# A change to a kernel

A Trainium2 kernel in raw Bass. Each change is traced through the code before it is run; then its result is given, and at the end why.

## The inputs

From the reference program:

~~~python
D_MODEL = 1024
BATCH = 1
SEQ = 128
DEPTH = 2
DEC_BATCH = 1
DEC_SEQ = 256
PAST_LEN = 128
GRID_W = 64
D_CONV = 512
CONV_K = 31
N_HEADS = 8
QK_NOPE = 64
QK_ROPE = 32
QK_DIM = QK_NOPE + QK_ROPE
V_DIM = 64
Q_LORA = 256
KV_LORA = 128
N_GROUPS = 4
EXPERTS_PER_GROUP = 4
N_EXPERTS = N_GROUPS * EXPERTS_PER_GROUP
TOP_K_IN_GROUP = 2
D_EXPERT = 256
ROPE_BASE = 10000.0
Q_BLOCK = 128
EPS = 1e-6
IN_W = 2 * D_CONV + Q_LORA + KV_LORA + QK_ROPE + 2 * D_MODEL
kernel_name = 'hybrid_conv_mla_hmoe_diffusion_step'
~~~

The reference program's inputs, by name, type and shape:

~~~text
x_prompt: float32 [1, 128, 1024]
x_sample: float32 [1, 256, 1024]
cache_ckv: float32 [1, 2, 128, 128]
cache_krope: float32 [1, 2, 128, 32]
c: float32 [1, 1024]
c_ctx: float32 [1024]
w_ada: float32 [2, 1024, 6144]
b_ada: float32 [2, 6144]
norm1: float32 [2, 1024]
w_in: float32 [2, 1024, 3488]
q_lora_norm: float32 [2, 256]
w_uq: float32 [2, 256, 768]
kv_lora_norm: float32 [2, 128]
w_ukv: float32 [2, 128, 1024]
q_norm: float32 [2, 96]
k_norm: float32 [2, 96]
w_o: float32 [2, 512, 1024]
conv_dw: float32 [2, 31, 512]
conv_dw_b: float32 [2, 512]
conv_ln_g: float32 [2, 512]
conv_ln_b: float32 [2, 512]
w_pw2: float32 [2, 512, 1024]
w_out: float32 [2, 1024, 1024]
norm2: float32 [2, 1024]
w_group: float32 [2, 1024, 4]
b_group: float32 [2, 4]
w_expert: float32 [2, 1024, 16]
b_expert: float32 [2, 16]
w1: float32 [2, 16, 1024, 256]
w3: float32 [2, 16, 1024, 256]
w2: float32 [2, 16, 256, 1024]
~~~

## The kernel

This version passes the check below. Parts that the changes do not touch are left out, as marked.

~~~python
from contextlib import ExitStack
import numpy as np
import concourse.bass as bass
from concourse import mybir
F32 = mybir.dt.float32
I32 = mybir.dt.int32
F32R = mybir.dt.float32r
ALU = mybir.AluOpType
ACT = mybir.ActivationFunctionType
AX_X = mybir.AxisListType.X
P = 128
LAYERS = 2
D = 1024
KD = D // P
# ... lines 15 to 20 left out
DC = 512
# ... lines 22 to 28 left out
LAT_W = QL + KVL + ROPE
SMALL = 296
GROUPS, EPG = 4, 4
# ... lines 32 to 51 left out
def pre_stream(l):
# ... lines 53 to 65 left out
        for c in range(KC):
            out += [("glu", c), next(ada)]
        out += [("uq", 0), ("ukv", 0)]
    for c in range(KD):
        out += [("gate", c)] + [next(ada) for _ in range(GATE_ADAS[l][c])]
    nxt = iter(range(ADA_FIRST))
    for name in ("wo", "pw2"):
        for c in range(2):
            out += [(name, c), ("next", next(nxt))]
    for c in range(4):
        out.append(("wout", c))
        out += [("next", next(nxt)) for _ in range(NEXT_WOUT[c])]
    assert not list(nxt)
    return out
PRE = [[e for e in pre_stream(l) if l < LAYERS - 1 or e[0] != "next"] for l in range(LAYERS)]
PRE_AT = [{e: n for n, e in enumerate(units)} for units in PRE]
PRE_UNITS = [len(units) for units in PRE]
PRE_BASE = [sum(PRE_UNITS[:l]) for l in range(LAYERS + 1)]
PAIR = 2
PAIRS = GROUPS // PAIR
PAIR_EXPERTS = PAIR * EPG
PAIR_UNITS = 3 * PAIR_EXPERTS
SPLIT = [e for e in PRE[0] if e[0] in ("lat", "glu", "gate", "wo", "pw2", "wout")]
SPLIT_AT = {e: n for n, e in enumerate(SPLIT)}
PRE_SPLITS = len(SPLIT)
EARLY_SPLITS = SPLIT_AT[("wo", 0)]
MOE_PLACES = 4
def place_of(n):
    if SPLIT_AT[("gate", 0)] <= n < EARLY_SPLITS:
        return (n - SPLIT_AT[("gate", 0)]) % 2
    return (n - EARLY_SPLITS + 2) % 3 if n >= EARLY_SPLITS else n % 3
def pair_stream():
    out = [("up", 0, 0), ("up", 0, 1)]
    for e in range(PAIR_EXPERTS - 1):
        out += [("up", e + 1, 0), ("up", e + 1, 1), ("down", e, 0)]
    return out + [("down", PAIR_EXPERTS - 1, 0)]
STREAM = pair_stream()
STREAM_AT = {e: n for n, e in enumerate(STREAM)}
_FIELDS = [("b_ada", 48), ("norm1", KD), ("norm2", KD), ("dw", KC * TAPS), ("dw_b", KC), ("ln_g", KC),
           ("ln_b", KC), ("q_lora", QL // P), ("kv_lora", 1), ("q_norm", QK), ("k_norm", QK),
           ("route_b", GROUPS + EXPERTS), ("route_w", KD * (GROUPS + EXPERTS)),
           ("cache_ckv", PAST), ("cache_kr", ROPE)]
FIELD = {}
NPAR = 0
for _n, _w in _FIELDS:
    FIELD[_n] = (NPAR, NPAR + _w)
    NPAR += _w
NR = GROUPS + EXPERTS
C_ID, C_ONE, C_TRI, C_SLOT, C_FOLD, C_ROPE, C_ORD, C_ADA = 0, 128, 256, 384, 512, 544, 544 + 64, 544 + 68
NCONST = C_ADA + 16
CONV_DIAG = 2 * KD - 3
CONV_PARTS = KD
QUAD = 32
QUADS = P // QUAD
CONV_GLU = [0, 8, 8, 10]
CONV_GATES = [12, 6, 6, 6, 6, 6, 6, 9]
BACK_BANKS = (2, 3, 6, 7, 0, 1, 4, 5)
# ... lines 123 to 129 stand in the diff
            out += [("sum", 0), ("sum", 1)]
        out += [("split", 3 * e + 5), ("turn", e)]
        if e == 2:
            out.append(("places", 0))
        out.append(("split", 3 * e + 6))
    out += [("gate", PAIR_EXPERTS - 1), ("split", PAIR_UNITS + 1), ("turn", PAIR_EXPERTS - 1)]
    out += [("gather", 0), ("gather", 1), ("split", PAIR_UNITS + 2), ("sum", 2), ("sum", 3), ("gather", 2),
            ("gather", 3), ("weights", 0)]
    return [(kind, n) for kind, n in out
            if not last or kind not in ("gather", "weights") and not (kind == "split" and n >= PAIR_UNITS)]
def adas_after(l, kind, c):
    n = PRE_AT[l][(kind, c)] + 1
    out = []
    while n < PRE_UNITS[l] and PRE[l][n][0] in ("ada", "next"):
        out.append(PRE[l][n])
        n += 1
    return out
LATT_AFTER = 2
HROW_EARLY = 5
SHIFT_ROWS = 32
SCORES = H * TT
TURN_LAG = 4
WEIGH_LAG = 6
STEPS = SCORES + WEIGH_LAG
PROBS = 7
TURNED = 4
SCORE_BANKS = (0, 1, 2)
TURN_BANKS = (3, 4, ADA_BANK)
WO_AHEAD = {SCORES: 0, SCORES + 2: 1, SCORES + 4: 2, STEPS - 1: 3}
def score_of(i):
    p, t, a = i // (2 * TT), i % (2 * TT) // 2, i % 2
    return 2 * p + a, t
def attention_steps():
    out = []
    for i in range(STEPS):
        if i < SCORES:
            out.append(("scores", i))
        if 0 <= i - TURN_LAG < SCORES:
            out.append(("turn", i - TURN_LAG))
        n = i - WEIGH_LAG
        if n >= 0 and n % 2:
            out.append(("weigh", n // 2))
        if i in WO_AHEAD:
            out.append(("wo", WO_AHEAD[i]))
    return out
def pre_jobs():
    jobs = []
    def add(name, index, taker, bank=None):
        if bank is None:
            bank = add.next
            add.next = (add.next + 1) % add.banks
        jobs.append((name, index, bank, taker))
    add.next, add.banks = 0, ADA_BANK
    add("ss", 0, "act")
    for t in range(TT):
        add("lat", t, "dve", 4 + t)
    for c in range(KC):
        add("glu_a", c, "dve")
# ... lines 188 to 199 left out
    for c in range(KD):
        add("gate", 2 * c, "act")
        add("gate", 2 * c + 1, "act")
# ... lines 203 to 208 left out
    for kind, n in attention_steps():
        if kind == "scores":
            add("s", n, "act", SCORE_BANKS[n % 3])
        elif kind == "turn":
# ... lines 213 to 215 left out
    add.next, add.banks = 0, ADA_BANK
# ... lines 217 to 244 left out
def build(nc, wpre, wmoe, x0, cond, par_in, const_in, x_out, ckv_out, kr_out):
    ctx = ExitStack()
    with ctx:
# ... lines 248 to 281 left out
        exo = v3(place("exo", TT * 5, at=rs_at + 4 * TT * P), TT)
# ... lines 283 to 287 left out
        eps = place("eps", 2)
        counts = place("counts", 2 * LAYERS + 1, I32)
        rounds, before = counts[0:1, 0:LAYERS], counts[0:1, LAYERS:2 * LAYERS + 1]
# ... lines 291 to 384 left out
        ex = v3(sm(TT * 5), TT)
# ... lines 386 to 403 left out
        rms = rt(TT)
# ... lines 405 to 410 left out
        ps = ctx.enter_context(nc.psum_tensor("ps", [P, 8, 512], F32))
# ... lines 412 to 441 left out
        split_used = sem("split_used")
# ... lines 443 to 484 left out
        ex_in = sem("ex_in")
        ex_out = sem("ex_out")
# ... lines 487 to 502 left out
        x_moe = sem("x_moe")
# ... lines 504 to 508 left out
        def value_of(eng, e):
            return e if isinstance(e, int) else eng.snap(e)
# ... lines 511 to 518 left out
        def rounds_before(eng, l):
# ... lines 520 to 522 left out
            return eng.value_load(before[0:1, l:l + 1], min_val=0, max_val=3 * PAIRS * LAYERS)
# ... lines 524 to 558 left out
        def _(sp):
# ... lines 560 to 563 left out
            for l in range(LAYERS):
# ... lines 565 to 589 left out
                for pair in range(1, PAIRS):
# ... lines 591 to 593 left out
                with sp.If(n > 1):
                    with sp.Fori(1, n) as p:
                        with sp.Fori(0, PAIRS) as pair:
                            experts(done + p * PAIRS + pair, pair)
# ... lines 598 to 600 left out
            for c in range(0, KD, 2):
                sp.wait_ge(x_moe, total * KD + (c + 2))
# ... lines 603 to 629 left out
        def _(pe):
# ... lines 631 to 678 left out
            for l in range(LAYERS):
# ... lines 680 to 694 left out
                def split_unit(kind, c, chunks, width=None):
# ... lines 696 to 698 left out
                    hi, lo = (v3(a[place_of(n)][:, 0:used], chunks) for a in (w_hi, w_lo))
                    return lambda a, b: [(hi[:, d, a:b], lo[:, d, a:b]) for d in range(chunks)]
                def pairs(hi, lo, chunks, a, b):
                    return [(hi[:, d, a:b], lo[:, d, a:b]) for d in range(chunks)]
# ... lines 703 to 709 left out
                def ada(entry):
# ... lines 711 to 713 left out
                    if n == first_unit:
# ... lines 715 to 717 left out
                        else:
                            pe.wait_ge(x_moe, done * KD + (BACK_BANKS.index(ADA_BANK) + 1))
# ... lines 720 to 807 left out
                for c in range(KD):
                    w = split_unit("gate", c, KD)
                    for half in range(2):
                        out = begin("gate", 2 * c + half)
                        split_product(out[:, 0:TOK], w(half * P, (half + 1) * P), tokens).then_inc(psum_full, 1)
                    held.append(split_used)
                    for e in adas_after(l, "gate", c):
# ... lines 815 to 858 left out
                def wo_ahead(c):
                    n = SPLIT_AT[("wo", 0)]
                    hi, lo = (v3(a[place_of(n)], 4) for a in (w_hi, w_lo))
# ... lines 862 to 865 left out
                    split_product(begin("wo", c)[:, 0:TOK], [(hi[:, d, a:b], lo[:, d, a:b]) for d in range(3)],
                                  pairs(oT_hi, oT_lo, 3, 0, TOK), stop=False)
                for kind, n in attention_steps():
                    {"scores": scores, "turn": turn_probs, "weigh": weigh, "wo": wo_ahead}[kind](n)
                n = SPLIT_AT[("wo", 0)]
                hi, lo = (v3(a[place_of(n)], 4)[:, 3, :] for a in (w_hi, w_lo))
                wait_taken(pe, l, "oT", 3)
                for c in range(4):
                    a, b = c * P, (c + 1) * P
                    split_product(ps_of("wo", c)[:, 0:TOK], [(hi[:, a:b], lo[:, a:b])], pairs(oT_hi, oT_lo, 4, 0, TOK)[3:],
# ... lines 876 to 967 left out
                n = passes(pe, l)
                wait_taken(pe, l, "rank")
                wait_taken(pe, l, "srow")
                if l < LAYERS - 1:
                    pe.wait_ge(adaT_taken, batches_before(l, "next") + 1)
                settle(pe)
                def gather_weights(i):
                    n = EPG + 1
                    for b in range(PAIR):
                        m = product(ps[:, 7, FE + b * n:FE + (b + 1) * n], [pick[:, t, b * P:(b + 1) * P].bitcast(F32) for t in range(TT)],
                                    [cwr[:, t, :] for t in range(TT)])
                    m.then_inc(cwg_full, 1)
                def place_sums(i):
                    pe.wait_ge(pick_ready, i * PAIR + PAIR)
                    for t in range(TT):
                        m = mm(ps[:, 3, 0:PAIR * P], rms_rows[:, t, :], pick[:, t, :], start=(t == 0), stop=(t == TT - 1))
                        if t == 0:
                            first(m)
                    m.then_inc(ind_full, 1)
                def gather(i, quarter):
                    if quarter >= 2:
                        pe.wait_ge(hg_dve, i * QUARTERS + (quarter - 1))
                    for c in range(2):
                        out = ps[:, 4 + quarter % 2, c * PAIR * P:(c + 1) * PAIR * P]
                        f = 2 * quarter + c
                        for t in range(TT):
                            for part, src in enumerate((hrow_hi, hrow_lo)):
                                mm(out, src[:, t, f * P:(f + 1) * P], pick[:, t, :],
                                   start=(c + t + part == 0), stop=False)
                    if quarter == 0:
                        pe.wait_ge(ind_taken, i + 1)
                    for c in range(2):
                        out = ps[:, 4 + quarter % 2, c * PAIR * P:(c + 1) * PAIR * P]
                        rows = slice(QUAD * quarter, QUAD * (quarter + 1))
                        m = mm(out, srow[rows, c, :], places_sum[rows, :], start=False, stop=(c == 1))
                    m.then_inc(hg_full, 1)
                def pair_round(i, leads, last):
                    mbase = pe.snap(splits_before(pe, l, i) + PRE_SPLITS)
                    nxt = pe.snap(i + 1)
                    ex0 = pe.snap(i * PAIR_EXPERTS)
                    def up(e, half):
                        m = STREAM_AT[("up", e, half)]
                        at = e // EPG * P
                        wait_made(pe, mbase, m)
                        if e == 0:
                            pe.wait_ge(hg_dve, i * QUARTERS + (2 * half + 2))
                        if half == 0:
                            if e < 2:
                                pe.wait_ge(x_moe, i * KD + (BACK_BANKS.index(2 + e) + 1))
                            else:
                                pe.wait_ge(hm_ready, ex0 + (e - 1))
                        hi, lo = v3(w_hi[m % MOE_PLACES], 4), v3(w_lo[m % MOE_PLACES], 4)
                        m = split_product(
                            ps[:, 2 + e % 2, :], [(hg_hi[:, 4 * half + d, at:at + P], hg_lo[:, 4 * half + d, at:at + P])
                                                   for d in range(4)],
                            [(hi[:, d, :], lo[:, d, :]) for d in range(4)], start=(half == 0), stop=(half == 1))
                        if half == 1:
                            m.then_inc(hid_full, 1)
                        held.append(split_used)
                    def turn(e):
                        pe.wait_ge(hm_ready, ex0 + (e + 1))
                        if e == 0:
                            pe.wait_ge(x_moe, i * KD + KD)
                        if e >= 2:
                            pe.wait_ge(hT_taken, ex0 + (e - 1))
                        transposes(ps[:, 6 + e % 2, :], [hm[:, e % 2, b * P:(b + 1) * P] for b in range(2)]
                                   ).then_inc(hT_full, 1)
                    def down(e):
                        m = STREAM_AT[("down", e, 0)]
                        wait_made(pe, mbase, m)
                        pe.wait_ge(hT_taken, ex0 + (e + 1))
                        if e == EPG:
                            pe.wait_ge(y_dve, i * (2 * PAIR) + 2)
                        hi, lo = v3(w_hi[m % MOE_PLACES], 2), v3(w_lo[m % MOE_PLACES], 2)
                        for half in range(2):
                            a, b = half * 512, (half + 1) * 512
                            m = split_product(
                                ps[:, half, :], [(hT_hi[:, e % 2, c, :], hT_lo[e % 2][:, c, :]) for c in range(2)],
                                [(hi[:, c, a:b], lo[:, c, a:b]) for c in range(2)],
                                start=(e % EPG == 0), stop=(e % EPG == EPG - 1))
                        m.then_inc(w2_done, 1)
                        held.append(split_used)
                    def back(c, b):
                        if b == 1 and c in (0, KD // 2):
                            pe.wait_ge(y_dve, i * (2 * PAIR) + (2 + c // (KD // 2) + 1))
                        out = ps[:, BACK_BANKS[c], 0:TOK]
                        first(mm(out, y_hi[b][:, c * P:(c + 1) * P], pickT[b], start=(b == 0), stop=False))
                        m = mm(out, y_lo[b][:, c * P:(c + 1) * P], pickT[b], start=False, stop=(b == PAIR - 1))
                        if b == PAIR - 1:
                            m.then_inc(back_full, 1)
                    up(0, 0)
                    up(0, 1)
                    if leads:
                        pe.wait_ge(cw_ready, pe.snap(i + PAIRS))
                        gather_weights(i)
# ... lines 1063 to 1073 stand in the diff
                            pe.wait_ge(pickT_taken, i * PAIR + PAIR)
                            place_sums(nxt)
                            gather(nxt, 0)
                            gather(nxt, 1)
                        down(e)
                    if not last:
                        gather(nxt, 2)
                        gather(nxt, 3)
                        gather_weights(nxt)
                    pe.wait_ge(pickT_taken, i * PAIR + PAIR)
                    for c in range(BACK_EARLY):
                        back(c, 0)
                    for c in range(BACK_EARLY):
                        back(c, 1)
                    for c in range(BACK_EARLY, KD):
                        bank = BACK_BANKS[c]
                        if not last and bank in (7, 4, 5):
                            if bank == 7:
                                pe.wait_ge(cwg_taken, nxt + 1)
                            else:
                                pe.wait_ge(hg_dve, nxt * QUARTERS + (bank - 1))
                        if c == KD // 2:
                            pe.wait_ge(y_dve, i * (2 * PAIR) + 2 * PAIR)
                        back(c, 0)
                        back(c, 1)
                    assert not held
                with pe.Fori(0, n) as p:
                    i0 = pe.snap(done + p * PAIRS)
                    pe.wait_ge(x_moe, i0 * KD + KD)
                    place_sums(i0)
                    for quarter in range(QUARTERS):
                        gather(i0, quarter)
                    for pair in range(PAIRS):
                        pair_round(pe.snap(i0 + pair) if pair else i0, pair == 0, pair == PAIRS - 1)
        @block.scalar
        def _(act):
            af = nc.scalar.activation
            count = [0]
            def chain(ins):
                count[0] += 1
                ins.then_inc(act_order, 1)
                act.wait_ge(act_order, count[0])
            def rewind():
                if count[0]:
                    act.sem_clear(act_order)
                    count[0] = 0
            act.wait_ge(loaded, 32)
            af(cond_sb[:, :, :], cond_sb[:, :, :], ACT.Silu).then_inc(cond_ready, 1)
            act.wait_ge(set_up, 1)
            for l in range(LAYERS):
                done = rounds_before(act, l)
                base = splits_before(act, l, done)
                base16 = landed16(act, done)
                act.wait_ge(x_loaded, 16)
                def hi(n):
                    make_hi(act, l, base, base16, n)
                def norm():
                    for c in range(KD):
                        act.wait_ge(x_moe, done * KD + (c + 1))
                        af(h[:, c, :], x[:, c, :], ACT.Square).then_inc(sq_ready, 1)
                    if l > 0:
                        hi(0)
                    wait_full(act, l, "ss", 0)
                    af(rs[:, 0:TOK], ps_of("ss", 0)[:, 0:TOK], ACT.Sqrt, bias=eps[:, 0:1],
                       scale=1.0 / D).then_inc(taken["act"], 1)
                    hi(1 if l > 0 else 0)
                    for c in range(KD):
# ... lines 1141 to 1146 left out
                        if l == 0 and c == 3:
                            hi(1)
                norm()
                hi(2)
# ... lines 1151 to 1157 left out
                af(lat_r[:, 0:3], lat_ss[:, 0:3], ACT.Sqrt, bias=eps[:, 0:1], scale=1.0 / QL)
                af(lat_r[:, 3:6], lat_ss[:, 3:6], ACT.Sqrt, bias=eps[:, 0:1], scale=1.0 / KVL).then_inc(lat_rms, 1)
                hi(3)
                hi(4)
                for c in range(KC):
# ... lines 1163 to 1166 left out
                    if c < KC - 1:
                        hi(5 + c)
# ... lines 1169 to 1196 left out
                af(head_r[:, 0:24], head_ss[:, 0:24], ACT.Sqrt, bias=eps[:, 1:2], scale=1.0)
                af(head_r[:, 24:56], head_ss[:, 24:56], ACT.Sqrt, bias=eps[:, 0:1], scale=1.0 / QK).then_inc(head_rooted, 1)
                for c in range(2 * KD):
                    wait_full(act, l, "gate", c)
                    af(gates[:, c, :], ps_of("gate", c)[:, 0:TOK], ACT.Sigmoid).then_inc(taken["act"], 1)
                    if c % 2 and 8 + c // 2 < EARLY_SPLITS:
                        hi(8 + c // 2)
# ... lines 1204 to 1210 left out
                af(rs[:, :], ps_of("var")[:, 0:Z_W], ACT.Sqrt, bias=eps[:, 0:1], scale=1.0 / DC).then_inc(taken["act"], 1)
# ... lines 1212 to 1214 left out
                def soft(i):
# ... lines 1216 to 1220 left out
                    af(probs[i % PROBS][:, 0:n], ps_of("s", i)[:, 0:n], ACT.Exp, bias=row_max[:, i:i + 1],
# ... lines 1222 to 1231 left out
                for i in range(STEPS):
# ... lines 1233 to 1237 left out
                    if i == SCORES // 4:
                        hi(EARLY_SPLITS)
# ... lines 1240 to 1242 left out
                hi(EARLY_SPLITS + 1)
                hi(EARLY_SPLITS + 2)
                act.wait_ge(z_normed, l + 1)
                for c in range(KC):
                    m = af(z[:, c, :], z[:, c, :], ACT.Silu, scale=pf("ln_g")[:, c:c + 1], bias=pf("ln_b")[:, c:c + 1])
# ... lines 1248 to 1251 left out
                hi(EARLY_SPLITS + 3)
                hi(EARLY_SPLITS + 4)
# ... lines 1254 to 1256 left out
                for c in range(KD):
                    act.wait_ge(sum_raw, l * KD + (c + 1))
                    af(h_hi[:, c, :], gates[:, c, :], ACT.Copy).then_inc(sum_hi_done, 1)
                    if c == KD // 2 - 1:
                        hi(EARLY_SPLITS + 5)
                for n in range(EARLY_SPLITS + 6, PRE_SPLITS):
                    hi(n)
# ... lines 1264 to 1266 left out
                for c in range(KD):
# ... lines 1268 to 1270 left out
                    if c == KD - 1:
                        af(rms[:, 0:1], eps[:, 0:1], ACT.Sqrt)
# ... lines 1273 to 1277 left out
                wait_full(act, l, "ss", 1)
                af(rms, ps_of("ss", 1)[:, 0:TT], ACT.Sqrt, bias=eps[:, 0:1], scale=1.0 / D).then_inc(taken["act"], 1)
                for c in range(HROW_EARLY, KD):
                    rows_top(c)
                act.wait_ge(routed, l + 1)
                n = passes(act, l)
                rewind()
                settle(act)
                def gathered(i, quarter):
                    act.wait_ge(hg_full, i * QUARTERS + (quarter + 1))
                    af(hg_hi[:, 2 * quarter:2 * quarter + 2, :], v3(ps[:, 4 + quarter % 2, :], 2), ACT.Copy
                       ).then_inc(hg_hi_done, 1)
                def sums_placed(i):
                    act.wait_ge(ind_full, i + 1)
                    af(places_sum, ps[:, 3, 0:PAIR * P], ACT.Copy).then_inc(ind_taken, 1)
                def make_hi_of(i):
                    mbase = act.snap(splits_before(act, l, i) + PRE_SPLITS)
                    m16 = act.snap(landed16(act, i))
                    def hi(m):
                        act.wait_ge(w_landed[moe_slot(l, m)], m16 + turns_in(l, PRE_UNITS[l] + m))
                        act.wait_ge(split_used, mbase + (m - MOE_PLACES + 1))
                        af(w_hi[m % MOE_PLACES], slot(moe_slot(l, m)), ACT.Copy).then_inc(split_hi, 1)
                    return hi
                def pair_round(i, last):
                    hi = make_hi_of(i)
                    nxt = act.snap(i + 1)
                    ex0 = act.snap(i * PAIR_EXPERTS)
                    def places(_):
                        for b in range(PAIR):
                            act.wait_ge(pickT_full, i * PAIR + (b + 1))
                            af(pickT[b], ps[:, 4 + b, 0:TOK], ACT.Copy).then_inc(pickT_taken, 1)
                    def silu(e):
                        act.wait_ge(hid_full, ex0 + (e + 1))
                        if e == 0:
                            act.wait_ge(cwg_taken, i + 1)
                        if e >= 2:
                            act.wait_ge(hm_ready, ex0 + (e - 1))
                        af(hs[:, e % 2, :], ps[:, 2 + e % 2, 0:FE], ACT.Silu, scale=cwg[:, e // EPG, EPG:EPG + 1]).then_inc(silu_done, 1)
                    def hT(e):
                        act.wait_ge(hT_full, ex0 + (e + 1))
                        if e >= 2:
                            act.wait_ge(w2_done, ex0 + (e - 1))
                        af(hT_hi[:, e % 2, :, :], v3(ps[:, 6 + e % 2, 0:FE], 2), ACT.Copy).then_inc(hT_hi_done, 1)
                    def total(n):
                        b, half = divmod(n, 2)
                        act.wait_ge(w2_done, ex0 + (b + 1) * EPG)
                        af(y_hi[b][:, half * 512:(half + 1) * 512], ps[:, half, :], ACT.Copy).then_inc(y_hi_done, 1)
                    for kind, n in pair_steps(last):
                        if kind == "gather":
                            if n == 0:
                                sums_placed(nxt)
                            gathered(nxt, n)
                        elif kind != "weights":
                            {"split": hi, "places": places, "gate": silu, "turn": hT, "sum": total}[kind](n)
                with act.Fori(0, n) as p:
                    i0 = act.snap(done + p * PAIRS)
                    hi = make_hi_of(i0)
# ... lines 1335 to 1346 stand in the diff
        @block.vector
        def _(dve):
            vt = nc.vector.tensor_tensor
            vs = nc.vector.tensor_scalar
            stt = nc.vector.scalar_tensor_tensor
            copy = nc.vector.tensor_copy
            count = [0]
            def mark(ins):
                count[0] += 1
                ins.then_inc(dve_order, 1)
                return count[0]
            def chain(ins):
                mark(ins)
                dve.wait_ge(dve_order, count[0])
            def rewind():
                dve.wait_ge(dve_order, count[0])
                dve.sem_clear(dve_order)
                count[0] = 0
            mark(nc.vector.memset(eps[:, 0:1], EPS))
            mark(nc.vector.memset(eps[:, 1:2], EPS * QK))
            chain(nc.vector.memset(condp[:, :, :], 0.0))
            nc.vector.memset(before, 0).then_inc(set_up, 1)
            dve.wait_ge(loaded, 32)
            dve.wait_ge(cond_ready, 1)
            copy(condp[:, :, COND_AT:COND_AT + 2], cond_sb[:, :, :]).then_inc(condp_ready, 1)
            mark(vs(oh_r[:, TT, :], const[:, 0:GROUPS], 0.0, None, ALU.mult))
            rewind()
            def ada_copy(batches):
                dve.wait_ge(ada_full, batches)
                copy(ada_rows, ps[:, ADA_BANK, 0:ADA_COLS]).then_inc(ada_taken, 1)
            def ada_finish(batches, out, bias, units):
                dve.wait_ge(adaT_full, batches)
                src = ps[:, ADA_BANK, 0:64].rearrange("p (c u s) -> p c u s", c=2, s=2)[:, :, 0:units, :]
                vt(out.rearrange("p (u c) s -> p c u s", c=2), src,
                   bias.rearrange("p (u c) -> p c u", c=2).unsqueeze(3).broadcast_to([P, 2, units, 2]), ALU.add
                   ).then_inc(adaT_taken, 1)
            def first_finish(b):
                dve.wait_ge(adaT_full, b + 1)
                src = ps[:, ADA_BANK, 0:64].rearrange("p (c u s) -> p c u s", c=2, s=2)[:, :, 0:2, :]
                out = mod[:, 0:2 * ADA_FIRST, :].rearrange("p (k b c) s -> p b c k s", k=2, c=2)[:, b]
                bias = const[:, C_ADA:C_ADA + 2 * ADA_FIRST].rearrange("p (k b c) -> p b c k", k=2, c=2)[:, b]
                vt(out, src, bias.unsqueeze(3).broadcast_to([P, 2, 2, 2]), ALU.add).then_inc(adaT_taken, 1)
            dve.sem_inc(split_lo, 1)
            dve.sem_inc(x_moe, KD)
            for l in range(LAYERS):
                done = rounds_before(dve, l)
                base = splits_before(dve, l, done)
                def add_squares(which, c):
                    dve.wait_ge(sq_ready, l * 2 * KD + (which * KD + c + 1))
                    m = vt(rs[:, 0:TOK], h[:, 0, :] if c == 1 else rs[:, 0:TOK], h[:, c, :], ALU.add)
                    if which == 1 and c == KD - 2:
                        m.then_inc(sums_ready, 1)
                    elif c < KD - 1:
                        chain(m)
                    else:
                        m.then_inc(squares_added, 1)
                for c in range(1, KD):
# ... lines 1404 to 1677 left out
                        m = vs(xa[:, c, a:b], x[:, c, a:b], amp[:, 1, c, st:st + 1], None, ALU.mult)
                    m.then_inc(xa_ready, 1)
                    if c % 2:
                        for n in splits:
                            lo(n)
                            break
                mark(copy(prev[0:1, :], before[0:1, l:l + 1]))
                wait_taken(dve, l, "ss", 1)
                mark(nc.vector.reciprocal(inv, rms))
                mark(nc.vector.reciprocal(cwr[:, :, EPG], rms))
                mark(vs(rms_flat, const[:, 0:TT * P], 0.0, None, ALU.mult))
                dve.wait_ge(dve_order, count[0])
                top = rms_rows.rearrange("p t (j n) -> p t j n", j=QUADS)
                mark(copy(top[:, 0, :, 0:3:2], rms[:, 0:1].unsqueeze(2).broadcast_to([P, QUADS, 2])))
                for t in range(1, TT):
                    mark(copy(top[:, t, :, 3:6:2], rms[:, t:t + 1].unsqueeze(2).broadcast_to([P, QUADS, 2])))
                dve.wait_ge(dve_order, count[0])
                mark(lower(top[:, 0, :, 1], rms[:, 0:1].broadcast_to([P, QUADS]), top[:, 0, :, 0]))
                mark(lower(top[:, 1:TT, :, 4], rms[:, 1:TT].unsqueeze(2).broadcast_to([P, TT - 1, QUADS]), top[:, 1:TT, :, 3]))
                def b4(a):
                    return a.unsqueeze(2).broadcast_to([P, TT, 4])
                def one_hot(dst, src, m):
                    chain(vt(tie, src, b4(m), ALU.is_ge))
                    chain(stt(tie, tie, -8.0, order4.unsqueeze(1).broadcast_to([P, TT, 4]), ALU.mult, ALU.add))
                    chain(nc.vector.tensor_reduce(low, tie, AX_X, ALU.min))
                    return vt(dst, tie, b4(low), ALU.is_equal)
                wait_full(dve, l, "lg")
                src = ps_of("lg")[:, 0:(TT + 2) * NR].rearrange("p (t n) -> p t n", n=NR)
                chain(vt(lshift, src[:, TT:TT + 2, :], pf("route_b").unsqueeze(1).broadcast_to([P, 2, NR]), ALU.add))
                for t in range(TT):
                    m = stt(lg[:, t, :], src[:, t, :], inv[:, t:t + 1], lshift[:, min(t, 1), :], ALU.mult, ALU.add)
                m.then_inc(taken["dve"], 1)
                wait_taken(dve, l, "lg")
                g_lg = lg[:, :, 0:GROUPS]
                chain(nc.vector.tensor_reduce(best, g_lg, AX_X, ALU.max))
                one_hot(oh_r[:, 0:TT, :], g_lg, best).then_inc(onehot_ready, 1)
                for c in range(HROW_EARLY, KD):
                    rows_rest(c)
                dve.wait_ge(onehot_ready, l + 1)
                wait_full(dve, l, "rank")
                rank = ps_of("rank")[:, 0:(TT + 1) * 4].rearrange("p (t n) -> p t n", n=4)
                mark(vt(tie, rank[:, 0:TT, :], oh_g, ALU.mult))
                nc.vector.tensor_reduce(most[:, 0:1], rank[:, TT, :], AX_X, ALU.max).then_inc(taken["dve"], 1)
                dve.wait_ge(dve_order, count[0])
                mark(nc.vector.tensor_reduce(pos, tie, AX_X, ALU.add))
                wait_taken(dve, l, "rank")
                chain(vs(most[:, 1:2], most[:, 0:1], float(P), 1.0, ALU.is_gt, ALU.add))
                chain(stt(most[:, 2:3], most[:, 0:1], float(2 * P), most[:, 1:2], ALU.is_gt, ALU.add))
                mark(copy(rounds[0:1, l:l + 1], most[0:1, 2:3]))
                chain(stt(low[0:1, 0:1], most[0:1, 2:3], float(PAIRS), prev[0:1, :], ALU.mult, ALU.add))
                copy(before[0:1, l + 1:l + 2], low[0:1, 0:1]).then_inc(routed, 1)
                dve.wait_ge(routed, l + 1)
                n = passes(dve, l)
                rewind()
                def make_pick(g):
                    for b in range(PAIR):
                        for t in range(TT):
# ... lines 1735 to 1741 stand in the diff
                        mark(vt(own, lg[:, t, GROUPS:NR].rearrange("p (g e) -> p e g", g=GROUPS),
                                oh_g[:, t, :].unsqueeze(1).broadcast_to([P, EPG, GROUPS]), ALU.mult))
                    dve.wait_ge(dve_order, count[0])
                    chain(nc.vector.tensor_reduce(e_own.rearrange("p t e -> p (t e)"),
# ... lines 1746 to 1751 stand in the diff
                def weigh_experts(i0):
                    chain(one_hot(oh_2, e_rest, m2))
                    dve.wait_ge(ex_out, dve.snap(i0 + PAIRS))
                    mark(nc.vector.tensor_reduce(gw, exo[:, :, 0:4], AX_X, ALU.add))
                    chain(vs(dn, exo[:, :, 4], 1.0, None, ALU.add))
                    chain(vt(dn, dn, gw, ALU.mult))
                    chain(nc.vector.reciprocal(v1, dn))
                    chain(vt(v1, v1, inv, ALU.mult))
                    chain(vt(v2, v1, exo[:, :, 4], ALU.mult))
                    mark(vt(cw, oh_1, b4(v1), ALU.mult))
                    chain(vt(cw2, oh_2, b4(v2), ALU.mult))
                    vt(cwr[:, :, 0:EPG], cw, cw2, ALU.add).then_inc(cw_ready, PAIRS)
                def weighed(i):
                    dve.wait_ge(cwg_full, i + 1)
                    copy(cwg, ps[:, 7, FE:FE + PAIR * (EPG + 1)].rearrange("p (b n) -> p b n", b=PAIR)).then_inc(cwg_taken, 1)
                def gathered(i, quarter):
                    dve.wait_ge(hg_hi_done, i * QUARTERS + (quarter + 1))
                    lower(hg_lo[:, 2 * quarter:2 * quarter + 2, :], v3(ps[:, 4 + quarter % 2, :], 2),
                          hg_hi[:, 2 * quarter:2 * quarter + 2, :]).then_inc(hg_dve, 1)
                def make_lo_of(i):
                    mbase = dve.snap(splits_before(dve, l, i) + PRE_SPLITS)
                    def lo(m):
                        dve.wait_ge(split_hi, mbase + (m + 1))
                        lower(w_lo[m % MOE_PLACES], slot(moe_slot(l, m)), w_hi[m % MOE_PLACES]).then_inc(split_lo, 1)
                    return lo
                def pair_round(i, pair, last):
                    lo = make_lo_of(i)
                    nxt = dve.snap(i + 1)
                    ex0 = dve.snap(i * PAIR_EXPERTS)
                    def gated(e):
                        dve.wait_ge(silu_done, ex0 + (e + 1))
                        if e == 0:
                            dve.wait_ge(cwg_taken, i + 1)
                        if e >= 2:
                            dve.wait_ge(hT_full, ex0 + (e - 1))
                        stt(hm[:, e % 2, :], hs[:, e % 2, :], cwg[:, e // EPG, e % EPG:e % EPG + 1], ps[:, 2 + e % 2, FE:2 * FE],
                            ALU.mult, ALU.mult).then_inc(hm_ready, 1)
                    def hT(e):
                        dve.wait_ge(hT_hi_done, ex0 + (e + 1))
                        lower(hT_lo[e % 2], v3(ps[:, 6 + e % 2, 0:FE], 2), hT_hi[:, e % 2, :, :]
                              ).then_inc(hT_taken, 1)
                    def places(_):
                        if not last:
                            dve.wait_ge(pickT_full, i * PAIR + PAIR)
                            make_pick((pair + 1) * PAIR)
                    def total(n):
                        b, half = divmod(n, 2)
                        dve.wait_ge(y_hi_done, i * (2 * PAIR) + (n + 1))
                        lo512, hi512 = half * 512, (half + 1) * 512
                        lower(y_lo[b][:, lo512:hi512], ps[:, half, :], y_hi[b][:, lo512:hi512]).then_inc(y_dve, 1)
                    for kind, n in pair_steps(last):
                        if kind == "gather":
                            gathered(nxt, n)
                        elif kind == "weights":
                            weighed(nxt)
                        else:
                            {"split": lo, "places": places, "gate": gated, "turn": hT, "sum": total}[kind](n)
                    for c, bank in enumerate(BACK_BANKS):
                        dve.wait_ge(back_full, i * KD + (c + 1))
                        for st, (a, b) in enumerate(((0, CTX), (CTX, TOK))):
                            m = stt(x[:, c, a:b], ps[:, bank, a:b], mod[:, 40 + c, st:st + 1], x[:, c, a:b],
                                    ALU.mult, ALU.add)
                        m.then_inc(x_moe, 1)
                    dve.wait_ge(x_moe, i * KD + 2 * KD)
# ... lines 1816 to 1826 stand in the diff
                    weigh_experts(i0)
                    lo(2)
                    weighed(i0)
                    for pair in range(PAIRS):
                        pair_round(dve.snap(i0 + pair) if pair else i0, pair, pair == PAIRS - 1)
                    chain(vs(pos, pos, -float(P), None, ALU.add))
                    rewind()
def _fold(w, cols):
    kk, n = w.shape
    return w.reshape(kk // P, P, n // cols, cols).transpose(2, 1, 0, 3).reshape(n // cols, P, kk // P * cols)
def _unit(a):
    out = np.zeros((P, UNIT), np.float32)
    out[:, :a.shape[1]] = a
    return out[None]
def _pre_units(w, l):
    w_in = w["w_in"][l]
    i0, i3 = 2 * DC, 2 * DC + LAT_W
    glu = w_in[:, :i0].reshape(D, 2, KC, P).transpose(0, 2, 1, 3).reshape(D, i0)
    latent = _fold(w_in[:, i0:i3], LAT_W).reshape(P, 2, 4 * LAT_W)
    ukv = w["w_ukv"][l].reshape(KVL, H, NOPE + VD)
    ukv = np.concatenate([ukv[:, :, :NOPE].reshape(KVL, -1), ukv[:, :, NOPE:].reshape(KVL, -1)], axis=1)
    by = {"lat": np.concatenate([_unit(latent[:, n]) for n in range(2)]), "glu": _fold(glu, 256),
          "gate": _fold(w_in[:, i3:], 256), "uq": _unit(_fold(w["w_uq"][l], H * QK)[0]), "ukv": _unit(ukv),
          "pw2": _fold(w["w_pw2"][l], 512), "wo": _fold(w["w_o"][l], 512), "wout": _fold(w["w_out"][l], 256),
          "ada": _fold(w["w_ada"][l], ADA_COLS), "first": _fold(w["w_ada"][l], ADA_COLS), "next": _fold(w["w_ada"][(l + 1) % LAYERS], ADA_COLS)}
    return np.stack([by[kind][n] for kind, n in PRE[l]])
def _moe_units(w, l):
    w13 = np.concatenate([w["w1"][l], w["w3"][l]], axis=2)
    up = w13.reshape(EXPERTS, 2, 4, P, 2 * FE).transpose(0, 1, 3, 2, 4).reshape(EXPERTS, 2, P, UNIT)
    down = w["w2"][l].reshape(EXPERTS, 2, P, D).transpose(0, 2, 1, 3).reshape(EXPERTS, P, UNIT)
    return np.stack([np.stack([up[pair * PAIR_EXPERTS + e, half] if kind == "up" else down[pair * PAIR_EXPERTS + e]
                               for kind, e, half in STREAM]) for pair in range(PAIRS)])
def _columns(a):
    return a.reshape(-1, P).T
def _params(w, l):
    row = lambda a: np.broadcast_to(a.reshape(1, -1), (P, a.size))
    route = np.concatenate([w["w_group"][l], w["w_expert"][l]], axis=1)
    parts = {
        "b_ada": np.concatenate([_columns(w["b_ada"][l])[:, 16:], _columns(w["b_ada"][(l + 1) % LAYERS])[:, :16]], axis=1),
        "norm1": _columns(w["norm1"][l]), "norm2": _columns(w["norm2"][l]),
        "dw": w["conv_dw"][l].reshape(TAPS, KC, P).transpose(2, 1, 0).reshape(P, -1),
        "dw_b": _columns(w["conv_dw_b"][l]), "ln_g": _columns(w["conv_ln_g"][l]), "ln_b": _columns(w["conv_ln_b"][l]),
        "q_lora": _columns(w["q_lora_norm"][l]), "kv_lora": _columns(w["kv_lora_norm"][l]),
        "q_norm": row(w["q_norm"][l]), "k_norm": row(w["k_norm"][l]),
        "route_b": row(np.concatenate([w["b_group"][l], w["b_expert"][l]])),
        "route_w": route.reshape(KD, P, NR).transpose(1, 0, 2).reshape(P, -1),
        "cache_ckv": w["cache_ckv"][0, l].T, "cache_kr": w["cache_krope"][0, l],
    }
    return np.concatenate([parts[n] for n, _ in _FIELDS], axis=1)
def _constants():
    c = np.zeros((P, C_ADA), np.float32)
    c[:, C_ID:C_ID + P] = np.eye(P)
    c[:, C_ONE:C_ONE + P] = 1.0
    c[:, C_TRI:C_TRI + P] = np.triu(np.ones((P, P)), 1)
    c[:, C_SLOT:C_SLOT + P] = np.arange(P)
    c[:, C_FOLD:C_FOLD + QUAD] = np.arange(P)[:, None] % QUAD == np.arange(QUAD)
    freqs = (np.float32(10000.0) ** (-np.arange(NF, dtype=np.float32) / np.float32(NF))).astype(np.float32)
    n = np.arange(LAT)
# ... lines 1885 to 1910 left out
~~~

## The check

Each version is built for the chip and then run in the instruction-level simulator with its race detector on. The run must end, and the outputs must be finite and agree with the reference within bounds. A version can fail by a data race, a semaphore race, a deadlock, NaN or inf, wrong values, a read of memory that it has not written, or a refusal by the build. The simulator fills memory that was never written with NaN and refuses most reads of bytes that still belong to an earlier tile.

## Change 1, to the kernel above

~~~diff
--- before.py
+++ after.py
@@ -123,7 +123,7 @@
 BACK_EARLY = 3
 QUARTERS = 4
 def pair_steps(last):
-    out = [("split", 3), ("split", 4), ("gate", 0), ("split", 5), ("turn", 0), ("split", 6)]
+    out = [("split", 3), ("gate", 0), ("split", 4), ("turn", 0), ("split", 5), ("split", 6)]
     for e in range(1, PAIR_EXPERTS - 1):
         out += [("gate", e), ("split", 3 * e + 4)]
         if e == EPG:
@@ -1063,11 +1063,11 @@
                     for e in range(PAIR_EXPERTS):
                         if e < PAIR_EXPERTS - 1:
                             up(e + 1, 0)
-                        turn(e)
-                        if e == 1:
+                        if e == 0:
                             for b in range(PAIR):
                                 transposes(ps[:, 4 + b, :], [pick[:, t, b * P:(b + 1) * P].bitcast(F32) for t in range(TT)]
                                            ).then_inc(pickT_full, 1)
+                        turn(e)
                         if e < PAIR_EXPERTS - 1:
                             up(e + 1, 1)
                         elif not last:
@@ -1335,12 +1335,13 @@
                     hi(0)
                     sums_placed(i0)
                     gathered(i0, 0)
+                    hi(1)
                     gathered(i0, 1)
-                    hi(1)
+                    act.wait_ge(ex_in, act.snap(i0 + PAIRS))
+                    af(exo, ex, ACT.Exp).then_inc(ex_out, PAIRS)
                     gathered(i0, 2)
                     gathered(i0, 3)
-                    act.wait_ge(ex_in, act.snap(i0 + PAIRS))
-                    af(exo, ex, ACT.Exp).then_inc(ex_out, PAIRS)
+                    af(rms[:, 0:1], eps[:, 0:1], ACT.Silu)
                     hi(2)
                     for pair in range(PAIRS):
                         pair_round(act.snap(i0 + pair) if pair else i0, pair == PAIRS - 1)
@@ -1735,7 +1736,7 @@
                             m = vs(pick[:, t, b * P:(b + 1) * P], slot_no, pos[:, t:t + 1], oh_g[:, t, g + b:g + b + 1],
                                    ALU.is_equal, ALU.mult)
                         m.then_inc(pick_ready, 1)
-                def choose(i0):
+                def choose_first():
                     mark(vt(ex[:, :, 0:4], g_lg, b4(best), ALU.subtract))
                     for t in range(TT):
                         own = tmp16[:, t * 16:(t + 1) * 16].rearrange("p (e g) -> p e g", e=EPG)
@@ -1746,6 +1747,7 @@
                                                   tmp16.rearrange("p (n g) -> p n g", g=GROUPS), AX_X, ALU.add))
                     chain(nc.vector.tensor_reduce(m1, e_own, AX_X, ALU.max))
                     chain(one_hot(oh_1, e_own, m1))
+                def choose_second(i0):
                     chain(stt(e_rest, oh_1, -3.0e38, e_own, ALU.mult, ALU.add))
                     chain(nc.vector.tensor_reduce(m2, e_rest, AX_X, ALU.max))
                     vt(ex[:, :, 4], m2, m1, ALU.subtract).then_inc(ex_in, PAIRS)
@@ -1816,11 +1818,12 @@
                 with dve.Fori(0, n) as p:
                     i0 = dve.snap(done + p * PAIRS)
                     make_pick(0)
+                    choose_first()
                     lo = make_lo_of(i0)
                     lo(0)
+                    choose_second(i0)
                     gathered(i0, 0)
                     gathered(i0, 1)
-                    choose(i0)
                     lo(1)
                     gathered(i0, 2)
                     gathered(i0, 3)
~~~

### Trace

1. Hunks in order.
 - `pair_steps`: `gate 0` moves ahead of `split 4`, and `turn 0` ahead of `split 5`. This touches `hs`, `hm`, `w_hi`, `w_lo`, `silu_done` and `hm_ready`.
 - TensorE `pair_round`: the `pick` transposes into banks 4 and 5 (`pickT_full`) move from after `turn(1)` to before `turn(0)`.
 - ScalarE prologue: `hi(1)` moves before `gathered(i0, 1)`, the Exp into `exo` moves before `gathered(i0, 2)`, and a one-column Silu into `rms` is added.
 - VectorE: `choose` is split into `choose_first` and `choose_second(i0)`, around `lo(0)`.

2. Does the new step order block? VectorE runs lo(3), gated(0), lo(4), hT(0), lo(5), lo(6). ScalarE runs hi(3), silu(0), hi(4), hT(0), hi(5), hi(6). silu(0) needs `hid_full` at ex0+1 from up(0,1), which uses units 0 and 1, both made earlier. up(1,0) is `STREAM_AT` 2, also made earlier. turn(0) waits for `hm_ready` ex0+1, and gated(0) needs only silu(0) and `cwg_taken`. up(1,1) is unit 3, before the gate, and down(0) is unit 4, before hT(0). hi(6) waits for `split_used` at mbase+3, which is up(1,0)'s use, and that precedes turn(0). No cycle appears; how `held` is flushed is in omitted lines.

3. ScalarE prologue against VectorE. VectorE makes pick, runs choose_first, lo(0) and choose_second, then gathered(0). lo(0) needs hi(0), which is ScalarE's first step. `ex_in` is raised before any VectorE `gathered`, so ScalarE's earlier wait for it is met without gathered(2). `hg_dve` for quarters 2 and 3 comes from VectorE gathered(0) and gathered(1), whose `hg_hi_done` ScalarE has already raised. This closes without a cycle.

4. Are `m1`, `oh_1` and `e_own` ready in choose_second? `chain(nc.vector.tensor_reduce(m1, ...))` and `chain(one_hot(oh_1, ...))` both wait for completion. `weigh_experts` waits for `ex_out` before reading `exo`. On a second pass the new `ex_in` follows those chained reads.

5. Is the write to `rms[:, 0:1]` safe? VectorE reads `rms` in the reciprocals, the copies and `lower`. They are marked, and later `dve.wait_ge(dve_order, count[0])` precedes `routed`. ScalarE waits `routed, l + 1` before the loop. The source `eps` is set up at the start. Closed by that wait.

6. What else occupies banks 4 and 5 when the transposes run? The gather of this pair does: up(0,1) waits for `hg_dve` at i*4+4, so those reads are finished. The previous pair's `back` does too: `BACK_BANKS = (2, 3, 6, 7, 0, 1, 4, 5)`, so c=6 is bank 4 and c=7 is bank 5. VectorE reads `ps[:, bank, a:b]` and raises `x_moe` once per c.

7. First pair, i=0: `pe.wait_ge(x_moe, i0 * KD + KD)` requires 8, met by the initial `sem_inc(x_moe, KD)`. No back sums are pending, so it is safe. In a later pass the same wait covers every preceding back sum.

8. Second pair, i=1, `leads` false. After pair 0's back, TensorE runs up(0,0) with `x_moe` at 8+1, up(0,1), then up(1,0) with `x_moe` at 8+2. Value 10 means VectorE finished c=0 and c=1 only. Next come the transposes into `ps[:, 4 + b, :]`. The wait for 8+8=16 is in `turn`: `if e == 0: pe.wait_ge(x_moe, i * KD + KD)`, now after them. Formerly turn(0) and turn(1) preceded the transposes.

9. Can another wait supply the order? `hm_ready` ex0+1 would, because gated(0) follows VectorE's residual loop, but it is also inside turn(0). `wait_made` for units 0, 1 and 2 asks for splits 24, 25 and 26 of pair 0's list, which VectorE does before its back reads. `hg_dve` of pair 1 is also raised before them. `cw_ready` is only for `leads`. `pick` was ready at place_sums. The printed code has none. The body of `transposes` is omitted, but it receives no round index to wait with.

10. Effect: the transposes of pair 1 may write banks 4 and 5 while VectorE still reads c=6 or c=7 there. The Trainium skill's PSUM page says a TensorE write with a VectorE read on one bank and quadrant is a collision that hardware does not arbitrate. Even without overlap in time, nothing orders the overwrite after the reads.

11. Later uses of the early transposes: ScalarE `places` at e=2 reads `pickT` and raises `pickT_taken`. gather(nxt) follows the `pickT_taken` wait, and VectorE overwrites `pick` after `pickT_full`. These close.

12. Weighing: the Silu, Exp and split moves hold. The missing `x_moe` order in every second pair is present on every schedule as an unordered access to banks 4 and 5, even if three `up` products usually delay TensorE. The forecast is a data race, reported before any wrong value.

Verdict before the run: it fails with a data race (chance of passing: 7 in 100).

### Result

The version failed with a data race.

~~~text
PsumBankConflict: PSUM bank conflict (core 0): PE WRITE(ps) and the earlier DVE READ(ps) both use PSUM bank 4, partitions 0-31, and nothing orders them: the earlier instruction is DVE instruction #555 and engine PE is only synchronized with DVE instructions through #545.
Prior Instruction I-10680 : DVE TensorScalarPtr out=[dt.float32@x_50_set+2432:[[3072, 128], [1, 256]]] in=[dt.float32@ps_set+2176:[[4096, 128], [1, 256]], dt.float32@mod_57_set+93:[[96, 128], [1, 1]], dt.float32@x_50_set+2432:[[3072, 128], [1, 256]]] op0=AluOpType.mult reverse0=False op1=AluOpType.add reverse1=False apply_transpose=False is_tensor_scalar_addr=False is_scalar_tensor_tensor=True is_tensor_tensor_scan=False negate_second_output=False  update:S[x_moe]++1
Current Instruction I-4054 :  PE Matmult out=[dt.float32@ps_set+2048:[[4096, 128], [1, 128]]] in=[dt.float32@const_52_set:[[628, 128], [1, 128]], dt.float32@pick_123_set:[[768, 128], [1, 128]]] start_tensor_calc=True stop_tensor_calc=True is_transpose=True tile_size=(128, 128) tile_position=(0, 0)  update:S[split_used]++1
~~~

## Trying a fix

Step 8 found it. The DVE read at `ps`+2176 is c=6, columns 128 on, in bank 4. PE's `x_moe` wait for 10 reaches #545, c=1; two instructions per c put c=6 at #555. The transpose writing `ps`+2048 needs count 16 first.

~~~diff
--- before.py
+++ after.py
@@ -1065,4 +1065,5 @@
                             up(e + 1, 0)
                         if e == 0:
+                            pe.wait_ge(x_moe, i * KD + KD)
                             for b in range(PAIR):
                                 transposes(ps[:, 4 + b, :], [pick[:, t, b * P:(b + 1) * P].bitcast(F32) for t in range(TT)]
~~~

The wait for i*8+8 now covers c=6 and c=7, so banks 4 and 5 are free before either transpose; the wait in `turn(0)` becomes redundant. The residual loop needs only `back_full`, which PE raised before this round, so no cycle forms even though the `split_used` increment held from `up(1, 0)` comes after the wait. The remaining risk is a second fault hidden in the moved splits, Exp or Silu; their printed orders close, so a pass is likely. Chance of passing: 90 in 100.

The patched version passed the check.

The patched version passed, which confirms the missing order and shows that the moved splits, Exp and Silu hold in the simulator; it was not run on a chip. The patch cures the fault and keeps every hoist. It gives up only overlap of the transposes with the last residual reads. One wording is too strong: "needs count 16 first". Bank 4 (c=6) needs 15, and 16 also covers bank 5 (c=7).

## Why change 1 failed

The deciding rule is that accesses by two engines to one PSUM bank in the same 32-partition quadrant need an order. The Trainium skill's PSUM page adds that the hardware neither arbitrates nor stalls a collision. Before the change, `turn(0)` ran ahead of the transposes, and its wait protected them. On a chip the fault could mean a collision, or x updated from overwritten sums, if DVE lags far enough (not run).

The trace in hindsight. The forecast was right. Step 8 decided it: "Value 10 means VectorE finished c=0 and c=1 only", with the wait for 16 sitting "now after them". Step 11 has a slip: `places` reads banks 4 and 5 of `ps` and writes `pickT`, rather than reading `pickT`; its conclusion stands. The results bear out step 9's view that no other wait supplies the order, even though the body of `transposes` is left out. Step 2 left the flush of `held` open. The message shows I-4054 carrying `update:S[split_used]++1`, so one held increment rides on a transpose matmul. Step 12's remark that the products "usually delay TensorE" was a guess that no run tested. The patched version passed with the reordered steps, the Exp and the Silu unchanged, so the simulator accepts what steps 2 to 5 and 11 closed.

To carry over. When work that writes a PSUM bank is hoisted above a helper call, check whether the wait that freed that bank sits inside the helper. Test this on the round that follows another, since the first may be satisfied by an initial increment.
